# Two mixed-attention transformer blocks on a 256-token, 2048-wide sequence

A Trainium2 kernel in Tile, and a series of changes to it. Each change is traced through the code, then its result is given.

Weight groups stream through "raw" and "wh"/"wl" tiles into matmuls that accumulate in "acc" PSUM tiles (4 slots), with fp32 operands split into a high and a low F32R part. Each finished group runs an evacuation function, and many of these spawn a generator (`na_all`, `fn_task` and others) whose steps are issued between the matmuls of later groups. A `yield` or a `settle` only decides where in the code order a generator's next instructions fall. Activations live in the shared tags "g" (30 slots), "t2" (8 slots) and the PSUM tag "m" (4 slots). Tracked tile accesses order writers and readers across the engines, and tiles of one tag receive their slots in the order of their first writes.

## The inputs

The reference program's inputs, by name, type and shape:

~~~text
x: float32 [1, 256, 2048]
mem: float32 [1, 256, 2048]
norm_mix_g: float32 [1, 2048]
w_in: float32 [1, 2048, 6160]
dn_conv_w: float32 [1, 4, 3072]
dn_a_log: float32 [1, 8]
dn_dt_bias: float32 [1, 8]
dn_norm_g: float32 [1, 128]
cf_dw_w: float32 [1, 31, 1024]
cf_dw_b: float32 [1, 1024]
cf_ln_g: float32 [1, 1024]
cf_ln_b: float32 [1, 1024]
w_out: float32 [1, 2048, 2048]
norm_xa_g: float32 [1, 2048]
norm_mem_g: float32 [1, 2048]
xa_wq: float32 [1, 2048, 2048]
xa_wk: float32 [1, 2048, 2048]
xa_wv: float32 [1, 2048, 2048]
xa_wo: float32 [1, 2048, 2048]
norm_mlp_g: float32 [1, 2048]
mlp_w1: float32 [1, 2048, 8192]
mlp_w2: float32 [1, 8192, 2048]
norm_final_g: float32 [2048]
c_2: float32 [1, 2048]
ctx_2: float32 [1, 256, 2048]
c_ctx_2: float32 [2048]
w_mod_2: float32 [1, 2048, 12288]
b_mod_2: float32 [1, 12288]
g_attn_2: float32 [1, 2048]
g_ffn_2: float32 [1, 2048]
w_in_2: float32 [1, 2048, 3136]
g_q_2: float32 [1, 512]
w_uq_2: float32 [1, 512, 1536]
g_kv_2: float32 [1, 512]
w_ukv_2: float32 [1, 512, 2048]
na_rpb_2: float32 [1, 4, 15, 31]
w_fnet_2: float32 [1, 4, 128, 128]
w_out_2: float32 [1, 2048, 2048]
w_up_2: float32 [1, 2048, 11264]
conv_w_2: float32 [1, 3, 11264]
conv_b_2: float32 [1, 11264]
w_down_2: float32 [1, 5632, 2048]
g_final_2: float32 [2048]
~~~

## The kernel

This version passes the check below. Parts that the changes do not touch are left out, as marked.

~~~python
import math
from collections import deque
from contextlib import ExitStack, nullcontext
from functools import partial
import numpy as np
import concourse.bass as bass
import concourse.tile as tile
from concourse import mybir
from concourse._compat import with_exitstack
F32 = mybir.dt.float32
F32R = mybir.dt.float32r
AF = mybir.ActivationFunctionType
ALU = mybir.AluOpType
AX = mybir.AxisListType
P = 128
D = 2048
T = 256
KT = D // P
EPS = 1e-6
NEG = -1.0e30
MEM_EARLY = 8
NH_DN = 8
NH_XA = 4
NH_MLA = 8
NH_NA = 4
VEC = {}
# ... lines 27 to 33 left out
NVEC = _n
PACK = {
# ... lines 36 to 46 left out
DEBUG = None
def dump(nc, name, ap):
    if DEBUG is not None and name in DEBUG:
        nc.gpsimd.dma_start(DEBUG[name], ap)
class KSet:
    def __init__(self, n):
        self.t = [None] * ((n + 1) // 2)
        self.ready = [False] * n
    def both(self, k):
        return self.t[k // 2][:, k % 2]
    def part(self, k, i):
        return self.t[k // 2][:, k % 2, i]
class Group:
# ... lines 60 to 67 left out
    def __init__(self, engine, cost, at):
        self.engine, self.cost, self.at = engine, cost, at
        self.t = 0.0
    def __getattr__(self, name):
        fn = getattr(self.engine, name)
        def issue(*a, **k):
            self.t = max(self.t, self.at()) + self.cost(name, *a, **k)
            return fn(*a, **k)
# ... lines 76 to 80 left out
        def columns(ap):
            return math.prod(ap.shape[1:])
        def pe(name, *a, **k):
            r = k["rhs"] if name == "matmul" else a[-1]
            return columns(r) / 2.4 * (1 if r.dtype != F32 else 4 if name == "matmul" else 2)
# ... lines 86 to 90 left out
        def act(name, o, *a, **k):
            return 220 + columns(o) / 1.4
# ... lines 93 to 95 left out
class Sched:
    AHEAD = 2
    LOAD = 4
    ROOM = (1500.0, 2500.0)
    BACK = 100
    FRONT = 0
    EARLY, LATE = 5000.0, 2000.0
# ... lines 103 to 109 left out
    def spawn(self, g, delay=1):
        def later():
            if delay:
                yield from self.settle(delay)
            yield from g
        self.sides.append(later())
    def settle(self, least=1, more=500.0):
        t = max(self.nc.vector.t, self.nc.scalar.t, self.nc.tensor.t if more > 500 else 0) + more
        while least > 0 or (self.nc.tensor.t < t and not self.forced):
            least -= 1
            yield
# ... lines 121 to 146 left out
    def load(self, gc):
# ... lines 148 to 150 left out
        raw = self.wp.tile([P, g.kc, g.cw], F32, name="raw", tag="raw", bufs=5)
        self.nc.sync.dma_start(raw, g.ap[g.c, (g.r0 + i) // g.kc])
        return raw
    def split(self, gc, raw):
        with self.priority(self.FRONT):
            return self.split1(gc, raw)
    def split1(self, gc, raw):
# ... lines 158 to 160 left out
        if g.kind == "hl":
            hl = self.wp.tile([P, g.kc, 2 * g.cw], F32R, name="wh", tag="wh", bufs=4)
            h, l = hl[:, :, :g.cw], hl[:, :, g.cw:]
        else:
            hl = None
            h = self.wp.tile([P, g.kc, g.cw], F32R, name="wh", tag="wh", bufs=4)
            l = self.wp.tile([P, g.kc, g.cw], F32R, name="wl", tag="wl", bufs=4)
# ... lines 168 to 170 left out
    def run(self, groups):
# ... lines 172 to 179 left out
        def evac():
            while ended:
                nc.lag = self.LATE
                ended.pop()()
                nc.lag = self.EARLY
        nl = ns = 0
        pt = None
        for ci, (g, (i, n)) in enumerate(todo):
# ... lines 188 to 209 left out
            if i == 0:
                pt = [self.psa.tile([P, 512], F32, name="acc", tag="acc", bufs=4) for _ in range(1 if g.kind == "hl" else 2)]
# ... lines 212 to 243 left out
def tile_two_blocks(ctx: ExitStack, tc: tile.TileContext, I: dict, out: bass.AP):
    nc = Core(tc.nc)
    B = {n: (I[n], cw, kc) for n, (_, _, _, cw, kc) in PACK.items()}
    cp = ctx.enter_context(tc.tile_pool(name="cp", bufs=1))
    wp = ctx.enter_context(tc.tile_pool(name="wp", bufs=1))
    gp = ctx.enter_context(tc.tile_pool(name="gp", bufs=1))
    psa = ctx.enter_context(tc.tile_pool(name="psa", bufs=1, space=bass.MemoryType.PSUM))
    drp = ctx.enter_context(tc.tile_pool(name="drp", bufs=2, space=bass.MemoryType.DRAM))
    sc = Sched(nc, wp, psa)
    groups = []
    def G(shape, dt=F32, name="g"):
        return gp.tile(shape, dt, name=name, tag="g", bufs=30)
    def T2(shape, dt=F32, name="t2"):
        return gp.tile(shape, dt, name=name, tag="t2", bufs=8)
    def M(name="m"):
        return psa.tile([P, 512], F32, name=name, tag="m", bufs=4)
    def C(shape, name, dt=F32):
        return cp.tile(shape, dt, name=name, tag=name)
    done = set()
    fins = {}
    def budget():
        if len(sc.bg) > 1:
            return 1000.0 if (0, 0) in qkv else 450.0
        return 600.0 if 1 not in done else 900.0 if 4 not in done else 350.0
# ... lines 268 to 281 left out
    nc.gpsimd.memset(nhalf, -0.5)
    def pin(i):
        tc.keep_in_program_order(i)
    def V(name, j, n=1):
        o, w = VEC[name]
        return vec[:, o + j:o + j + n]
    def transpose(o, i):
        nc.tensor.transpose(o, i, ident)
    uid = [0]
    def small(n, name):
        uid[0] += 1
        return C([P, n], f"{name}{uid[0]}")
    def rstd(ss, n, dim, name):
        v = small(n, name + "v")
        r = small(n, name)
        nc.vector.tensor_scalar(out=v, in0=ss, scalar1=1.0 / dim, scalar2=EPS, op0=ALU.mult, op1=ALU.add)
        nc.gpsimd.tensor_tensor(out=r, in0=v, in1=nhalf[:, :n], op=ALU.pow)
        return r
    def sumsq(src, acc):
        junk = T2([P, 512], name="junk")
        return nc.scalar.activation(junk[:, :src.shape[-1]], src, AF.Square, accum_out=acc)
    def kslot(ks, j):
        p = j // 2
        if ks.t[p] is None:
            ks.t[p] = G([P, 2, 2, T], F32R, "kt")
        return ks.t[p][:, :, 0], ks.t[p][:, :, 1]
    def split(src, H, L):
        nc.scalar.activation(H, src, AF.Copy)
        nc.vector.tensor_tensor(out=L, in0=src, in1=H.bitcast(F32), op=ALU.subtract)
    def ktiles(ks, j, n, src, scale=None, bias=None, func=None):
        for a0 in range(0, n, 2):
            H, L = kslot(ks, j + a0)
            m = M("tp")
            mv = m.rearrange("p (a t) -> p a t", a=2)
            for a in range(2):
                for tt in range(2):
                    transpose(mv[:, a, tt * P:(tt + 1) * P], src(tt, a0 + a))
            if scale is None:
                split(mv, H, L)
            elif bias is None:
                for a in range(2):
                    g = scale(j + a0 + a)
                    nc.scalar.activation(H[:, a], mv[:, a], AF.Copy, scale=g)
                    nc.vector.scalar_tensor_tensor(out=L[:, a], in0=mv[:, a], scalar=g,
                                                   in1=H[:, a].bitcast(F32), op0=ALU.mult, op1=ALU.subtract)
            else:
                tmp = T2([P, 2, T], name="ktmp")
                for a in range(2):
                    nc.scalar.activation(tmp[:, a], mv[:, a], func or AF.Identity,
                                         scale=scale(j + a0 + a), bias=bias(j + a0 + a))
                split(tmp, H, L)
            ks.ready[j + a0] = ks.ready[j + a0 + 1] = True
            yield
    def fm_load(name, g):
        t = G([P, 4, T], name="fm")
        nc.sync.dma_start(t, I[name][g])
        return t
    def fm_ktiles(ks, j, src, scale, bias=None):
        for a0 in (0, 2):
            H, L = kslot(ks, j + a0)
# ... lines 342 to 358 left out
    def wsum(pt, dst):
        tmp = T2([P, 2, T], name="wtmp")
        for a, p in enumerate(pt):
            nc.scalar.activation(tmp[:, a], p[:, T:], AF.Copy)
            nc.vector.tensor_tensor(out=dst[:, a], in0=p[:, :T], in1=tmp[:, a], op=ALU.add)
    def evac(pt, dst, scale=None):
        for tt in range(2):
            if scale is None:
                nc.scalar.activation(dst[:, tt], pt[tt], AF.Copy)
            else:
                nc.scalar.activation(dst[:, tt], pt[tt], AF.Copy, scale=scale[:, tt:tt + 1])
# ... lines 370 to 446 left out
        def load(g):
            fm[g] = fm_load("xT", g)
        def tiles(g):
            for _ in fm_ktiles(xk, 4 * g, fm[g], lambda j: V("norm_mix_g", j)):
                pass
# ... lines 452 to 486 left out
    def evac_ba(pt):
        raw = T2([16, 2, T], name="baT")
        hlsum(pt[0], 16, 64, raw[:, 0], raw[:, 1])
        sc.spawn(ba_task(raw[:, 0]))
# ... lines 491 to 500 left out
        def v28(name):
            return small(16, name).rearrange("p (t n) -> p t n", t=2)
# ... lines 503 to 546 left out
    def bc(v, hg, c):
        return v[:, c, 4 * hg:4 * hg + 4].rearrange("p (h o) -> p h o", o=1).broadcast_to([P, 4, P])
# ... lines 549 to 605 left out
    def delta_task(hg):
# ... lines 607 to 623 left out
        DT = G([P, 2, 4, P], name="DT")
# ... lines 625 to 633 left out
        AT, QK = G([P, 2, 4, P], name="AT"), G([P, 2, 4, P], name="QK")
# ... lines 635 to 644 left out
        def level(lv):
            E_ = G([P, 2, 4, P], name="E")
# ... lines 647 to 649 left out
        ad, xd, yd = (drp.tile([8, 8, 16, 16], F32, name=n) for n in ("ad", "xd", "yd"))
        blk = lambda t, b: t.rearrange("p c h k -> p (c h) k")[16 * b:16 * b + 16, :, 16 * b:16 * b + 16]
        yield from sc.settle()
        for b in range(8):
            nc.sync.dma_start(ad[:, b].rearrange("c s k -> s c k"), blk(AT, b))
        X, Y = G([P, 2, 4, P], name="X"), G([P, 2, 4, P], name="Y")
        nc.gpsimd.memset(X, 0.0)
        nc.gpsimd.memset(Y, 0.0)
        yield from sc.settle(1, 7000.0)
        Ai, Xi, Yi, Wi = (T2([64, 16, 16], name=n) for n in ("Ai", "Xi", "Yi", "Wi"))
        nc.sync.dma_start(Ai.rearrange("p s k -> p (s k)"), ad.rearrange("c b s k -> (c b) (s k)"))
        nc.vector.tensor_copy(Xi, eye16)
        yield from sc.settle(1, 5000.0)
# ... lines 663 to 672 left out
        for src, d, dst in ((Xi, xd, X), (Yi, yd, Y)):
            nc.sync.dma_start(d.rearrange("c b s k -> (c b) (s k)"), src.rearrange("p s k -> p (s k)"))
        yield from sc.settle(1, 5000.0)
        for d, dst in ((xd, X), (yd, Y)):
            for b in range(8):
                nc.sync.dma_start(blk(dst, b), d[:, b].rearrange("c s k -> s c k"))
        En = level(4)
        yield from sc.settle(1, 10000.0)
        for lv in range(4, 7):
            E_ = En
            Pm = G([P, 2, 4, P], name="Pm")
            for c in range(2):
                m = M("pe")
                for h in range(4):
                    nc.tensor.matmul(m[:, h * P:(h + 1) * P], lhsT=E_[:, c, h], rhs=X[:, c, h], start=True, stop=True)
                nc.scalar.activation(Pm[:, c], m.rearrange("p (h d) -> p h d", h=4), AF.Copy)
            if lv < 6:
                En = level(lv + 1)
            yield from sc.settle()
            for c in range(2):
                if lv < 6:
                    m = M("dx")
                    for h in range(4):
                        nc.tensor.matmul(m[:, h * P:(h + 1) * P], lhsT=Y[:, c, h], rhs=Pm[:, c, h], start=True, stop=True)
                m2 = M("dy")
                for h in range(4):
                    nc.tensor.matmul(m2[:, h * P:(h + 1) * P], lhsT=Pm[:, c, h], rhs=Y[:, c, h], start=True, stop=True)
                if lv < 6:
                    nc.vector.tensor_tensor(out=X[:, c], in0=X[:, c], in1=m.rearrange("p (h d) -> p h d", h=4), op=ALU.subtract)
                nc.vector.tensor_tensor(out=Y[:, c], in0=Y[:, c], in1=m2.rearrange("p (h d) -> p h d", h=4), op=ALU.subtract)
            yield from sc.settle()
        vn = G([P, 2, 4, P], name="vn")
        m = M("u0")
        for h in range(4):
            nc.tensor.matmul(m[:, h * P:(h + 1) * P], lhsT=Y[:, 0, h], rhs=vb[:, 0, h], start=True, stop=True)
        nc.scalar.activation(vn[:, 0], m.rearrange("p (h d) -> p h d", h=4), AF.Copy)
        wT, qdT = G([P, 4, P], name="wT"), G([P, 4, P], name="qdT")
        m = M("wt")
        for h in range(4):
            nc.tensor.matmul(m[:, h * P:(h + 1) * P], lhsT=kbg[:, h], rhs=Y[:, 1, h], start=True, stop=True)
        nc.scalar.activation(wT, m.rearrange("p (h d) -> p h d", h=4), AF.Copy)
        m = M("qd")
        for h in range(4):
            transpose(m[:, h * P:(h + 1) * P], qdec[:, h])
        nc.vector.tensor_copy(qdT, m.rearrange("p (h d) -> p h d", h=4))
        yield from sc.settle()
        S1 = G([P, 4, P], name="S1")
        m = M("s1")
        for h in range(4):
            nc.tensor.matmul(m[:, h * P:(h + 1) * P], lhsT=kdec[:, h], rhs=vn[:, 0, h], start=True, stop=True)
        nc.scalar.activation(S1, m.rearrange("p (h d) -> p h d", h=4), AF.Copy)
        yield from sc.settle()
        m = M("u1")
        for h in range(4):
            nc.tensor.matmul(m[:, h * P:(h + 1) * P], lhsT=Y[:, 1, h], rhs=vb[:, 1, h], start=True, stop=False)
            nc.tensor.matmul(m[:, h * P:(h + 1) * P], lhsT=wT[:, h], rhs=S1[:, h], start=False, stop=True)
        nc.scalar.activation(vn[:, 1], m.rearrange("p (h d) -> p h d", h=4), AF.Copy)
        yield from sc.settle()
        o = G([P, 2, 4, P], name="o")
        ss = small(8, "oss").rearrange("p (t n) -> p t n", t=2)
        for c in range(2):
            m = M("oo")
            for h in range(4):
                if c == 1:
                    nc.tensor.matmul(m[:, h * P:(h + 1) * P], lhsT=qdT[:, h], rhs=S1[:, h], start=True, stop=False)
                nc.tensor.matmul(m[:, h * P:(h + 1) * P], lhsT=QK[:, c, h], rhs=vn[:, c, h], start=c == 0, stop=True)
            nc.scalar.activation(o[:, c], m.rearrange("p (h d) -> p h d", h=4), AF.Copy)
        yield from sc.settle()
        osq = G([P, 2, 4, P], name="osq")
        nc.gpsimd.tensor_tensor(out=osq, in0=o, in1=o, op=ALU.mult)
        for c in range(2):
            nc.vector.tensor_reduce(out=ss[:, c], in_=osq[:, c], axis=AX.X, op=ALU.add)
        ro = rstd(ss.rearrange("p t n -> p (t n)"), 8, P, "ro").rearrange("p (t n) -> p t n", t=2)
        dump(nc, f"o{hg}", o)
        yield from sc.settle(1, 3000.0)
        while hg not in zt:
            yield
        z = zt[hg]
        for c in range(2):
            for h in range(4):
                nc.vector.scalar_tensor_tensor(out=o[:, c, h], in0=o[:, c, h], scalar=ro[:, c, h:h + 1],
                                               in1=z[:, c, h * P:(h + 1) * P], op0=ALU.mult, op1=ALU.mult)
        yield from sc.settle()
        yield from ktiles(wok, 4 * hg, 4, lambda tt, a: o[:, tt, a], scale=lambda j: V("dn_norm_g", 0))
    glu = {}
    cfm = {}
    def evac_glu_b(i):
        def f(pt):
            s = T2([P, 2, T], name="gsig")
            wsum(pt, s)
            sc.spawn(glu_b_task(i, s), 0)
        return f
# ... lines 765 to 772 left out
    def evac_glu_a(i):
        def f(pt):
            x = T2([P, 2, T], name="glx")
            wsum(pt, x)
            sc.spawn(glu_a_task(i, x), 0)
# ... lines 778 to 802 left out
    def ln_task():
        tok = [G([P, 2, 512], name="ctok") for _ in range(2)]
        bs = small(24, "bs").rearrange("p (t g s) -> p t g s", t=2, g=2)
        for i in range(2):
            for tt in range(2):
                m = M("ln")
                for a in range(4):
                    transpose(m[:, a * P:(a + 1) * P], cfm[i][:, a, tt * P:(tt + 1) * P])
                nc.scalar.activation(tok[i][:, tt], m, AF.Copy)
                nc.vector.bn_stats(bs[:, tt, i], tok[i][:, tt])
                yield
        mv = small(4, "mv").rearrange("p (t s) -> p t s", t=2)
        for tt in range(2):
            nc.vector.bn_aggr(mv[:, tt], bs[:, tt].rearrange("p g s -> p (g s)"))
        v, r = small(2, "lnv"), small(2, "lnr")
        nc.vector.tensor_scalar(out=v, in0=mv[:, :, 1], scalar1=EPS, scalar2=None, op0=ALU.add)
        nc.gpsimd.tensor_tensor(out=r, in0=v, in1=nhalf[:, :2], op=ALU.pow)
        yield
        for i in range(2):
            for tt in range(2):
                nc.vector.tensor_scalar(out=tok[i][:, tt], in0=tok[i][:, tt], scalar1=mv[:, tt, 0:1], scalar2=r[:, tt:tt + 1],
                                        op0=ALU.subtract, op1=ALU.mult)
        yield from sc.settle()
        for i in range(2):
            yield from ktiles(wok, 8 + 4 * i, 4, lambda tt, a: tok[i][:, tt, a * P:(a + 1) * P],
                              scale=lambda j: V("cf_ln_g", j - 8), bias=lambda j: V("cf_ln_b", j - 8), func=AF.Silu)
    kall = list(range(16))
    def wh(W, c, ks, evac):
        return Group(W, 0, c, ks, kall, evac, kind="wh")
    for i in range(4):
        groups.append(wh(B["w_glu"], 4 + i, xk, evac_glu_b(i)))
        groups.append(wh(B["w_glu"], i, xk, evac_glu_a(i)))
    for hg in range(2):
        for w in range(3):
            for half in range(2):
                groups.append(wh(B["w_qkv"], w * 4 + hg * 2 + half, xk, evac_qkv(w, hg, half)))
            if hg == 0 and w == 0:
                groups.append(Group(B["w_ba"], 0, 0, xk, kall, evac_ba, kind="hl"))
    for hg in range(2):
        groups.append(Group(B["w_z"], 0, hg, xk, kall, evac_z(hg)))
    mk = KSet(16)
    def norm_load(src, ks, gain, bias, name):
        tl, fm = [], []
        ssq = small(8, name + "s").rearrange("p (t n) -> p t n", t=2)
        for g in range(4):
            tg = G([P, 2, 512], name=name)
            nc.sync.dma_start(tg, I[src][:, g * 512:(g + 1) * 512].rearrange("(t p) n -> p t n", p=P))
            tl.append(tg)
        yield
# ... lines 852 to 859 left out
        yield from sc.settle()
        rb = T2([P, 1, T], name=name + "b")
        along_tokens(r, rb[:, 0])
        for g in range(4):
            nc.vector.tensor_tensor(out=fm[g], in0=fm[g], in1=rb.broadcast_to([P, 4, T]), op=ALU.mult)
            yield from fm_ktiles(ks, 4 * g, fm[g], gain, bias)
    kT, vtok, T_ = {}, {}, {}
    def evac_feat(name, store, key, half, then=None):
# ... lines 868 to 877 left out
    def evac_parts(store, key, half):
        def f(pt):
            if half == 0:
                T_["parts", id(store), key] = KSet(4)
            x = T2([P, 2, T], name="fx")
            wsum(pt, x)
            split(x, *kslot(T_["parts", id(store), key], 2 * half))
            if half == 1:
                store[key] = T_["parts", id(store), key]
        return f
    def evac_keep(name, store, key):
        def f(pt):
            tok = G([P, 2, 512], name=name)
            evac(pt, tok)
            store[key] = tok
        return f
    for h in range(4):
        for half in range(2):
            groups.append(wh(B["xa_wk"], h * 2 + half, mk, evac_feat("kT", kT, h, half)))
        if h == 0:
            groups[-2].early = (MEM_EARLY, lambda: sc.spawn(norm_load("mem", mk, lambda j: V("norm_mem_g", j), None, "mem")))
    for h in range(4):
        groups.append(Group(B["xa_wv"], 0, h, mk, kall, evac_keep("vt", vtok, h)))
    res = [None] * 4
    h1k, h2k = KSet(16), KSet(16)
    def load_res():
        st["mod"] = True
        for g in range(4):
            res[g] = G([P, 2, 512], name="res")
            nc.sync.dma_start(res[g], I["x"][:, g * 512:(g + 1) * 512].rearrange("(t p) n -> p t n", p=P))
    def evac_res(g, ks, gname, ssq, key):
        def f(pt):
# ... lines 910 to 926 left out
    def softmax(src, scale, e):
        n = len(src)
        mx, nb, sm, rs = (gp.tile([P, 2], F32, name=x, tag=x, bufs=6) for x in ("mx", "nb", "sme", "rse"))
        for a in range(n):
            nc.vector.tensor_reduce(out=mx[:, a:a + 1], in_=src[a], axis=AX.X, op=ALU.max)
        if isinstance(scale, float):
            nc.vector.tensor_scalar(out=nb[:, :n], in0=mx[:, :n], scalar1=-scale, scalar2=None, op0=ALU.mult)
        else:
            nc.vector.scalar_tensor_tensor(out=nb[:, :n], in0=mx[:, :n], scalar=-1.0, in1=scale, op0=ALU.mult, op1=ALU.mult)
        yield from sc.settle()
        for a in range(n):
            nc.scalar.activation(e[:, a], src[a], AF.Exp, bias=nb[:, a:a + 1],
                                 scale=scale if isinstance(scale, float) else scale[:, a:a + 1], accum_out=sm[:, a:a + 1])
        yield from sc.settle()
        nc.vector.reciprocal(rs[:, :n], sm[:, :n])
        for a in range(n):
            nc.vector.tensor_scalar(out=e[:, a], in0=e[:, a], scalar1=rs[:, a:a + 1], scalar2=None, op0=ALU.mult)
        yield from sc.settle()
# ... lines 945 to 1025 left out
    def mlp1(s):
        for g in range(8):
            groups.append(wh(B["mlp_w1"], s * 8 + g, h2k, evac_relu(segk[s], 2 * g)))
    def mlp2(s):
        for g in range(4):
            groups.append(Group(B["mlp_w2"], s * 16, g, segk[s], kall, evac_w2(g, s == 3)))
# ... lines 1032 to 1034 left out
    def brow(name, g):
        b = T2([P, 512], name="brw")
        nc.scalar.dma_start(b, I[name][g * 512:(g + 1) * 512].partition_broadcast(P))
        return b
    def norm_mod(ss4, key, ks, scale, bias):
        ss = small(2, key + "s")
        nc.vector.tensor_reduce(out=ss, in_=ss4, axis=AX.X, op=ALU.add)
# ... lines 1042 to 1062 left out
    def evac_low(ks, gname, key):
        def f(pt):
            tok = G([P, 2, 512], name=key)
            ss = small(2, key + "s")
            evac(pt, tok)
            for tt in range(2):
                sumsq(tok[:, tt], ss[:, tt:tt + 1])
            st[key] = rstd(ss, 2, 512, key)
            sc.spawn(ktiles(ks, 0, 4, lambda tt, a: tok[:, tt, a * P:(a + 1) * P], scale=lambda j: V(gname, j)))
        return f
    kr = []
    def load_rope():
        if "cos" not in T_:
            t = C([P, 2, 2, 64], "rope")
            pin(nc.sync.dma_start(t, I["rope"]))
            T_["cos"], T_["sin"] = t[:, 0], t[:, 1]
    def rope(dst, src, tt, tmp):
# ... lines 1080 to 1089 left out
    def kr_task(raw):
# ... lines 1091 to 1106 left out
        kh, kl = kr[0][:, 0, :T], kr[0][0:64, 1, :T]
        nc.scalar.activation(kh, m[:, :T], AF.Copy)
        nc.vector.tensor_tensor(out=kl, in0=m[0:64, :T], in1=kh[0:64].bitcast(F32), op=ALU.subtract)
        T_["krx"] = True
        yield
    def evac_kr(isx):
        def f(pt):
            raw = T2([64, 2, T], name="krw")
            hlsum(pt[0], 64, 64, raw[:, 0], raw[:, 1])
            if isx:
                sc.spawn(kr_task(raw[:, 0]))
                return
            kr.append(G([P, 2, 512], F32R, name="kr"))
            kh, kl = kr[0][:, 0, T:], kr[0][0:64, 1, T:]
            for c in range(2):
                nc.scalar.activation(kh[64 * c:64 * (c + 1)], raw[:, 0], AF.Copy)
            nc.vector.tensor_tensor(out=kl, in0=raw[:, 0], in1=kh[0:64].bitcast(F32), op=ALU.subtract)
            T_["krc"] = True
        return f
    qnT, knT, vn_ = {}, {}, {}
    def evac_vn(x):
        def f(pt):
            vn_[x] = [G([P, 2, 512], F32R, name="vn") for _ in range(2)]
            for tt in range(2):
                split(pt[tt], vn_[x][0][:, tt], vn_[x][1][:, tt])
            if x == "x":
                sc.spawn(na_all())
        return f
    for isx, ks in ((False, hck), (True, hk)):
        x = "x" if isx else "c"
        low = lambda: Group(B["w_ckv"], 0, 0, ks, kall, evac_low(ckvk if isx else ckvck, "g_kv", "rkv" + x))
        if not isx:
            groups.append(low())
            groups[-1].early = (16, lambda: (sc.need_mod(1), sc.spawn(norm_load("ctx", hck, lambda j: modc[:, 1, j:j + 1], lambda j: modc[:, 0, j:j + 1], "ctx"))))
            groups.append(Group(B["w_kr"], 0, 0, ks, kall, evac_kr(isx), kind="hl"))
        else:
            for half in range(2):
                groups.append(wh(B["w_qkn"], half, ks, evac_parts(qnT, 0, half)))
            groups.append(Group(B["w_vf"], 0, 1, ks, kall, lambda pt: evac_f(pt)))
        for half in range(2):
            groups.append(wh(B["w_qkn"], 2 + half, ks, evac_parts(knT, x, half)))
        groups.append(Group(B["w_vf"], 0, 0, ks, kall, evac_vn(x)))
        if isx:
            groups.append(low())
            groups.append(Group(B["w_kr"], 0, 0, ks, kall, evac_kr(isx), kind="hl"))
            groups.append(Group(B["w_cq"], 0, 0, ks, kall, evac_low(cqk, "g_q", "rq")))
    def need_mod(w):
        n = 0
        while w not in done:
            n += 1
            assert n < 20000
            sc.bgstep(1500.0)
            sc.forced = True
            sc.step()
            sc.forced = False
    sc.need_mod = need_mod
# ... lines 1163 to 1165 left out
    def evac_ukv(x, i):
        def f(pt):
            if i not in knp:
                knp[i] = [G([P, 2, 512], F32R, name="knp") for _ in range(2)]
                kv[i] = [G([P, 4, 2, P], F32R, name="kv") for _ in range(2)]
                T_[("kn", i)] = 0
            kt = T2([P, 2, 2, P], name="kt" + x)
            r = st["rkv" + x]
            o = 0 if x == "x" else 2
            for tt in range(2):
                pv = pt[tt].rearrange("p (h k d) -> p k h d", h=2, k=2)
                g = r[:, tt:tt + 1]
                nc.scalar.activation(kt[:, tt], pv[:, 0], AF.Copy, scale=g)
                nc.scalar.activation(kv[i][0][:, o + tt], pv[:, 1], AF.Copy, scale=g)
                nc.vector.scalar_tensor_tensor(out=kv[i][1][:, o + tt], in0=pv[:, 1], scalar=g,
                                               in1=kv[i][0][:, o + tt].bitcast(F32), op0=ALU.mult, op1=ALU.subtract)
            sc.spawn(kn_task(x, i, kt))
        return f
    def kn_task(x, i, kt):
        m = M("tp")
        mv = m.rearrange("p (a t) -> p a t", a=2)
        for a in range(2):
            for tt in range(2):
                transpose(mv[:, a, tt * P:(tt + 1) * P], kt[:, tt, a])
        o = slice(0, 256) if x == "x" else slice(256, 512)
        split(mv, knp[i][0][:, :, o], knp[i][1][:, :, o])
        T_[("kn", i)] += 1
# ... lines 1193 to 1200 left out
    def uq_task(i, tok):
        rp = T2([P, 2, 2, 2, 64], name="rp")
        tmp = T2([P, 2, 64], name="rtmp")
        tv = tok.rearrange("p t (h d) -> p t h d", h=2)
        for tt in range(2):
            rope(rp[:, tt, :, 0], tv[:, tt, :, 128:192], tt, tmp)
        nc.vector.tensor_copy(rp[:, :, :, 1], rp[:, :, :, 0])
        q = G([P, 2, 2, T], F32R, name="q")
        rs = T2([P, 2, T], F32R, name="qr")
        rh = T2([P, 2, T], F32R, name="qrh")
        yield from sc.settle()
        m, m2 = M("tp"), M("tp2")
        mv, m2v = m.rearrange("p (a t) -> p a t", a=2), m2.rearrange("p (a t) -> p a t", a=2)
        for a in range(2):
            for tt in range(2):
                transpose(mv[:, a, tt * P:(tt + 1) * P], tv[:, tt, a, 0:P])
                transpose(m2v[:, a, tt * P:(tt + 1) * P], rp[:, tt, a].rearrange("p c d -> p (c d)"))
        split(mv, q[:, 0], q[:, 1])
        nc.scalar.activation(rs[0:64], m2v[0:64], AF.Copy)
        nc.scalar.activation(rh[64:P], m2v[64:P], AF.Copy)
        nc.vector.tensor_tensor(out=rs[64:P], in0=m2v[64:P], in1=rh[64:P].bitcast(F32), op=ALU.subtract)
        yield from sc.settle()
# ... lines 1223 to 1229 left out
    def mla_head(i, a, q, rs):
        kH, kL = knp[i]
        ms = [M("ms") for _ in range(2)]
        for tt in range(2):
            t = slice(tt * P, (tt + 1) * P)
            for j, (x, k) in enumerate(((q[:, 0, a, t], kH[:, a]), (q[:, 0, a, t], kL[:, a]), (q[:, 1, a, t], kH[:, a]),
                                        (rs[:, a, t], kr[0][:, 0]), (rs[0:64, a, t], kr[0][0:64, 1]))):
                nc.tensor.matmul(ms[tt], lhsT=x, rhs=k, start=j == 0, stop=j == 4)
        yield
        e = G([P, 2, 512], name="me")
        yield from softmax(ms, 192 ** -0.5, e)
        pH, pL = (G([P, 4, T], F32R, name=n) for n in ("mpH", "mpL"))
        for tt in range(2):
            m = M("mt")
            mv = m.rearrange("p (k t) -> p k t", k=4)
            for kt in range(4):
                transpose(mv[:, kt], e[:, tt, kt * P:(kt + 1) * P])
            t = slice(tt * P, (tt + 1) * P)
            split(mv, pH[:, :, t], pL[:, :, t])
        yield from sc.settle()
        m = M("mo")
        for j in range(12):
            kt, p = j // 3, j % 3
            nc.tensor.matmul(m[:, :T], lhsT=kv[i][p == 1][:, kt, a], rhs=(pL if p == 2 else pH)[:, kt], start=j == 0, stop=j == 11)
        H, L = kslot(w2k, 2 * i)
        split(m[:, :T], H[:, a], L[:, a])
        w2k.ready[2 * i + a] = True
        yield
    def na_task(h):
        while 0 not in qnT or "x" not in knT or "c" not in knT or "x" not in vn_ or "c" not in vn_:
            yield
        bias = T2([P, 2, T], name="nab")
        nc.gpsimd.dma_start(bias, I["na_bias"][h].rearrange("(t p) n -> p t n", p=P))
        yield
        ms = [M("ns") for _ in range(2)]
        for tt in range(2):
            t = slice(tt * P, (tt + 1) * P)
            for x, o in (("x", 0), ("c", 256)):
                for j, (a, b) in enumerate(((0, 0), (0, 1), (1, 0))):
                    nc.tensor.matmul(ms[tt][:, o:o + 256], lhsT=qnT[0].part(h, a)[:, t], rhs=knT[x].part(h, b), start=j == 0, stop=j == 2)
        yield
        e = G([P, 2, 512], name="ne")
        for tt in range(2):
            nc.vector.scalar_tensor_tensor(out=e[:, tt, 0:256], in0=ms[tt][:, 0:256], scalar=P ** -0.5, in1=bias[:, tt], op0=ALU.mult, op1=ALU.add)
            nc.scalar.activation(e[:, tt, 256:512], ms[tt][:, 256:512], AF.Copy, scale=P ** -0.5)
        yield from sc.settle()
        yield from softmax([e[:, tt] for tt in range(2)], 1.0, e)
        pH, pL = (G([P, 4, T], F32R, name=n) for n in ("npH", "npL"))
        for tt in range(2):
            m = M("nt")
            mv = m.rearrange("p (k t) -> p k t", k=4)
            for kt in range(4):
                transpose(mv[:, kt], e[:, tt, kt * P:(kt + 1) * P])
            t = slice(tt * P, (tt + 1) * P)
            split(mv, pH[:, :, t], pL[:, :, t])
        yield from sc.settle()
        m = M("no")
        for j in range(12):
            kt, p = j // 3, j % 3
            v = vn_["x" if kt < 2 else "c"][p == 1]
            nc.tensor.matmul(m[:, :T], lhsT=v[:, kt % 2, h * P:(h + 1) * P], rhs=(pL if p == 2 else pH)[:, kt], start=j == 0, stop=j == 11)
        H, L = kslot(w2k, 8 + h - h % 2)
        split(m[:, :T], H[:, h % 2], L[:, h % 2])
        w2k.ready[8 + h] = True
        yield
    def na_all():
        for h in range(4):
            while h > 1 and not w2k.ready[8 + h - 2]:
                yield
            sc.spawn(na_task(h))
            for _ in range(4):
                yield
    def evac_f(pt):
        tok = G([P, 2, 512], name="ftok")
        evac(pt, tok)
        sc.spawn(fn_task(tok))
    def fn_task(tok):
        cw = G([P, 6, P], name="dftc")
        dc, wf = cw[:, 0:2], cw[:, 2:6]
        nc.sync.dma_start(dc, I["dft_c"])
        nc.sync.dma_start(wf, I["w_fnet"].rearrange("g c d -> c g d"))
        yield from sc.settle(1, 4000.0)
        m1 = G([P, 2, 4, P], name="m1")
        for b in range(2):
            m = M("fm")
            for g in range(4):
                nc.tensor.matmul(m[:, g * P:(g + 1) * P], lhsT=dc[:, b], rhs=wf[:, g], start=True, stop=True)
            nc.scalar.activation(m1[:, b], m.rearrange("p (g d) -> p g d", g=4), AF.Copy)
        dl = G([P, 2, 512], name="dftl")
        pin(nc.sync.dma_start(dl, I["dft_l"]))
        yield from sc.settle(1, 4000.0)
        for g in range(4):
            m = M("fa")
            for tt in range(2):
                nc.tensor.matmul(m, lhsT=tok[:, tt, g * P:(g + 1) * P], rhs=dl[:, tt], start=tt == 0, stop=tt == 1)
            a = T2([P, 2, T], name="fat")
            nc.scalar.activation(a, m.rearrange("p (a t) -> p a t", a=2), AF.Copy)
            yield
            m = M("fo")
            for b in range(2):
                nc.tensor.matmul(m[:, :T], lhsT=m1[:, b, g], rhs=a[:, b], start=b == 0, stop=b == 1)
            H, L = kslot(w2k, 12 + g - g % 2)
            split(m[:, :T], H[:, g % 2], L[:, g % 2])
            w2k.ready[12 + g] = True
            yield
    ss5 = C([P, 2, 4], "ss5")
    h3k = KSet(16)
    def evac_gate(g, which, ssq, fin):
        def f(pt):
            if which == 2 and g == 3 and ssq is not None:
                st["gt2"] = True
            need_mod(which)
            gt = gts[which][g // 2][:, g % 2]
            for tt in range(2):
                tmp = T2([P, 512], name="gtmp")
                nc.vector.tensor_tensor(out=tmp, in0=pt[tt], in1=gt, op=ALU.mult)
                nc.vector.tensor_tensor(out=res[g][:, tt], in0=res[g][:, tt], in1=tmp, op=ALU.add)
# ... lines 1347 to 1353 left out
    def mid_norm():
        while 4 not in done:
            yield
        yield from norm_mod(ss5, "r5", h3k, lambda j: modv[:, 3, j:j + 1], lambda j: modv[:, 2, j:j + 1])
    k4 = list(range(4))
    for i in range(4):
        groups.append(Group(B["w_ukv"], 0, i, ckvck, k4, evac_ukv("c", i)))
        groups.append(Group(B["w_ukv"], 0, i, ckvk, k4, evac_ukv("x", i)))
        groups.append(Group(B["w_uq"], 0, i, cqk, k4, evac_uq(i)))
        groups.append(Group(B["w_out_2"], 8, i, w2k, list(range(8, 16)), evac_gate(i, 2, None, None)))
    for g in range(4):
        groups.append(Group(B["w_out_2"], 0, g, w2k, list(range(8)), evac_gate(g, 2, ss5, mid_norm)))
    upt = {}
    def evac_up(i, isgate, ks, j):
        def f(pt):
            x = T2([P, 2, T], name="ux")
            wsum(pt, x)
            sc.spawn(up_task(i, x, isgate, ks, j))
        return f
    def up_task(i, x, isgate, ks, j):
        u = T2([P, 2, T], name="ug" if isgate else "uv")
        o0 = VEC["conv_w"][0]
        for a in range(2):
            ft = (0 if isgate else 44) + 2 * i + a
            w = [vec[:, o0 + ft * 3 + q:o0 + ft * 3 + q + 1] for q in range(3)]
            nc.scalar.activation(u[:, a], x[:, a], AF.Identity, scale=w[1], bias=V("conv_b", ft))
            nc.vector.scalar_tensor_tensor(out=u[:, a, 1:], in0=x[:, a, :T - 1], scalar=w[0], in1=u[:, a, 1:], op0=ALU.mult, op1=ALU.add)
            nc.vector.scalar_tensor_tensor(out=u[:, a, :T - 1], in0=x[:, a, 1:], scalar=w[2], in1=u[:, a, :T - 1], op0=ALU.mult, op1=ALU.add)
# ... lines 1382 to 1399 left out
    def finish():
# ... lines 1401 to 1403 left out
        for g in range(4):
            nc.vector.tensor_scalar(out=og[g][:, 0], in0=og[g][:, 0], scalar1=r[:, 0:1], scalar2=None, op0=ALU.mult)
            nc.scalar.activation(og[g][:, 1], og[g][:, 1], AF.Copy, scale=r[:, 1:2])
            nc.sync.dma_start(out[:, g * 512:(g + 1) * 512].rearrange("(t p) n -> p t n", p=P), og[g])
        yield
    def gain(g):
# ... lines 1410 to 1413 left out
    def ff2(s):
        a, b = segs[s]
        last = s == len(segs) - 1
        for g in range(4):
            groups.append(Group(B["w_down"], 2 * a, g, dk[s], list(range(2 * (b - a))),
                                evac_gate(g, 5, ss6 if last else None, finish if last else None)))
    for f in ((ff1, 0), (ff1, 1), (ff2, 0), (ff1, 2), (ff2, 1), (ff1, 3), (ff2, 2), (ff2, 3)):
# ... lines 1421 to 1427 left out
def layout(inputs):
    f = {k: np.asarray(v) for k, v in inputs.items()}
    c = np.ascontiguousarray
    def fm(v):
        return v.reshape(-1, P).T
    parts = {
        "norm_mix_g": fm(f["norm_mix_g"][0]), "norm_xa_g": fm(f["norm_xa_g"][0]), "norm_mem_g": fm(f["norm_mem_g"][0]),
        "norm_mlp_g": fm(f["norm_mlp_g"][0]), "g_attn": fm(f["g_attn_2"][0]), "g_ffn": fm(f["g_ffn_2"][0]),
        "cf_ln_g": fm(f["cf_ln_g"][0]), "cf_ln_b": fm(f["cf_ln_b"][0]), "cf_dw_b": fm(f["cf_dw_b"][0]),
        "cf_dw_w": f["cf_dw_w"][0].T.reshape(8, P, 31).transpose(1, 0, 2).reshape(P, -1),
        "dn_conv_w": f["dn_conv_w"][0].T.reshape(24, P, 4).transpose(1, 0, 2).reshape(P, -1),
        "dn_norm_g": fm(f["dn_norm_g"][0]), "g_q": fm(f["g_q_2"][0]), "g_kv": fm(f["g_kv_2"][0]),
        "b_mod": fm(f["b_mod_2"][0]),
        "conv_w": f["conv_w_2"][0].T.reshape(88, P, 3).transpose(1, 0, 2).reshape(P, -1),
        "conv_b": fm(f["conv_b_2"][0]), "c": fm(f["c_2"][0]), "c_ctx": fm(f["c_ctx_2"]),
    }
    vec = np.concatenate([parts[n] for n in VEC], axis=1)
    A = {"vec": c(vec), "x": c(f["x"][0]), "mem": c(f["mem"][0]), "ctx": c(f["ctx_2"][0])}
    for n, s in (("w_fnet", "w_fnet_2"), ("dn_a_log", "dn_a_log"), ("dn_dt_bias", "dn_dt_bias")):
        A[n] = c(f[s][0])
    for n, (s, c0, c1, cw, kc) in PACK.items():
        w = f[s][0][:, c0:c1]
        w = w.reshape(w.shape[0] // (kc * P), kc, P, (c1 - c0) // cw, cw).transpose(3, 0, 2, 1, 4)
        A[n] = c(w.reshape(w.shape[0], w.shape[1], P, kc * cw))
    A["b_mod"] = c(f["b_mod_2"])
    A["norm_final_g"], A["g_final"] = c(f["norm_final_g"]), c(f["g_final_2"])
    for n in ("x", "mem", "ctx"):
        A[n + "T"] = c(A[n].T.reshape(4, 4, P, T).transpose(0, 2, 1, 3))
    i = np.arange(P)
    A["ident"] = np.eye(P, dtype=np.float32)
    A["eye16"] = np.ascontiguousarray(np.broadcast_to(np.eye(16, dtype=np.float32), (64, 16, 16)))
    A["upper"] = (i[:, None] <= i[None, :]).astype(np.float32)
    A["dmask"] = np.where(i[:, None] <= i[None, :], 0.0, NEG).astype(np.float32)
    lm = np.zeros((P, 3, P), np.float32)
    for lv in range(3):
        b = 16 << lv
        lm[:, lv] = ((i[:, None] // (2 * b) == i[None, :] // (2 * b)) & (i[None, :] % (2 * b) >= b) & (i[:, None] % (2 * b) < b))
    A["lmask"] = lm
    pos = np.arange(T)
    fr = 10000.0 ** (-np.arange(16, dtype=np.float64) / 16)
    ar, ac = (pos // 64)[:, None] * fr, (pos % 64)[:, None] * fr
    cos = np.concatenate([np.cos(ar), np.cos(ar), np.cos(ac), np.cos(ac)], 1)
    sin = np.concatenate([-np.sin(ar), np.sin(ar), -np.sin(ac), np.sin(ac)], 1)
    A["rope"] = c(np.stack([cos, sin]).reshape(2, 2, P, 64).transpose(2, 0, 1, 3).astype(np.float32))
    t = np.arange(T)
    ang = 2 * np.pi * (np.outer(t, t) % T) / T
    A["dft_l"] = c(np.concatenate([np.cos(ang), np.sin(ang)], 1).reshape(2, P, 512).transpose(1, 0, 2).astype(np.float32))
    ch = np.arange(P)
    ang = 2 * np.pi * (np.outer(ch, ch) % P) / P
    nrm = 1.0 / math.sqrt(T * P)
    A["dft_c"] = c(np.stack([np.cos(ang) * nrm, -np.sin(ang) * nrm]).transpose(1, 0, 2).astype(np.float32))
    r, w = pos // 64, pos % 64
    lo = np.clip(w - 8, 0, 48)
    inside = (w[None, :] >= lo[:, None]) & (w[None, :] < lo[:, None] + 16)
    ri = r[None, :] - r[:, None] + 7
    ci = np.clip(w[None, :] - w[:, None] + 15, 0, 30)
    rpb = f["na_rpb_2"][0]
    A["na_bias"] = c(np.where(inside[None], rpb[:, ri, ci], np.float32(NEG)).astype(rpb.dtype))
    return A
def kernel(**inputs):
    import concourse.bacc as _bacc
    import concourse.tile as _tile
    from concourse.bass_utils import run_bass_kernel_spmd as _run
    nc = _bacc.Bacc("TRN2", target_bir_lowering=False, num_devices=1)
    arrays = {f"in_{n}": a for n, a in layout(inputs).items()}
    aps = {n[3:]: nc.dram_tensor(n, a.shape, mybir.dt.from_np(a.dtype), kind="ExternalInput").ap() for n, a in arrays.items()}
    out = nc.dram_tensor("out_0", (T, D), F32, kind="ExternalOutput").ap()
    with _tile.TileContext(nc, schedule_with_timeline_sim=True) as tc:
        tile_two_blocks(tc, aps, out)
    r = _run(nc, [arrays], core_ids=[0])
    return r.results[0]["out_0"].reshape(1, T, D)
~~~

## The check

Each version is built for the chip and then run in the instruction-level simulator with its race detector on. The run must end, and the outputs must be finite and agree with the reference within bounds. A version can fail by a data race (a PSUM bank conflict among them), a semaphore race, a deadlock, NaN or inf, wrong values, a read of memory that it has not written, or a refusal by the build. The simulator fills memory that was never written with NaN and refuses most reads of bytes that still belong to an earlier tile. Tile gives a tile its slot at its first write; tiles of one tag take their slots in the order in which the code first writes them, while other ready work may be reordered; a deadlock over slots is found when the kernel is built.

## Change 1, to the kernel above

~~~diff
--- before.py
+++ after.py
@@ -1304,20 +1304,20 @@
         evac(pt, tok)
         sc.spawn(fn_task(tok))
     def fn_task(tok):
-        cw = G([P, 6, P], name="dftc")
-        dc, wf = cw[:, 0:2], cw[:, 2:6]
-        nc.sync.dma_start(dc, I["dft_c"])
-        nc.sync.dma_start(wf, I["w_fnet"].rearrange("g c d -> c g d"))
-        yield from sc.settle(1, 4000.0)
-        m1 = G([P, 2, 4, P], name="m1")
+        dl = G([P, 2, 512], name="dftl")
+        dc = T2([P, 2, P], name="dftc")
+        wf = T2([P, 4, P], name="wf")
+        nc.scalar.dma_start(dl, I["dft_l"])
+        nc.scalar.dma_start(dc, I["dft_c"])
+        nc.scalar.dma_start(wf, I["w_fnet"].rearrange("g c d -> c g d"))
+        yield
+        m1 = [T2([P, 4, P], name="m1"), T2([P, 4, P], name="m2")]
         for b in range(2):
             m = M("fm")
             for g in range(4):
                 nc.tensor.matmul(m[:, g * P:(g + 1) * P], lhsT=dc[:, b], rhs=wf[:, g], start=True, stop=True)
-            nc.scalar.activation(m1[:, b], m.rearrange("p (g d) -> p g d", g=4), AF.Copy)
-        dl = G([P, 2, 512], name="dftl")
-        pin(nc.sync.dma_start(dl, I["dft_l"]))
-        yield from sc.settle(1, 4000.0)
+            nc.scalar.activation(m1[b], m.rearrange("p (g d) -> p g d", g=4), AF.Copy)
+        yield
         for g in range(4):
             m = M("fa")
             for tt in range(2):
@@ -1327,7 +1327,7 @@
             yield
             m = M("fo")
             for b in range(2):
-                nc.tensor.matmul(m[:, :T], lhsT=m1[:, b, g], rhs=a[:, b], start=b == 0, stop=b == 1)
+                nc.tensor.matmul(m[:, :T], lhsT=m1[b][:, g], rhs=a[:, b], start=b == 0, stop=b == 1)
             H, L = kslot(w2k, 12 + g - g % 2)
             split(m[:, :T], H[:, g % 2], L[:, g % 2])
             w2k.ready[12 + g] = True
@@ -1492,7 +1492,7 @@
     arrays = {f"in_{n}": a for n, a in layout(inputs).items()}
     aps = {n[3:]: nc.dram_tensor(n, a.shape, mybir.dt.from_np(a.dtype), kind="ExternalInput").ap() for n, a in arrays.items()}
     out = nc.dram_tensor("out_0", (T, D), F32, kind="ExternalOutput").ap()
-    with _tile.TileContext(nc, schedule_with_timeline_sim=True) as tc:
+    with _tile.TileContext(nc) as tc:
         tile_two_blocks(tc, aps, out)
     r = _run(nc, [arrays], core_ids=[0])
     return r.results[0]["out_0"].reshape(1, T, D)
~~~

In `fn_task` the constant loads move to the scalar queue and are issued together, `dc`, `wf` and a split `m1` become `T2` tiles, plain yields replace the settles, and the timeline-simulation scheduling option is dropped. Two things are to be checked: whether the eight "t2" buffers suffice while `m1` is held through the `g` loop, and whether the unpinned `dl` load gets its "g" slot without a circular wait.

`dc` and `wf` are read only by the eight `fm` matmuls, and the two `m1` tiles are read by the `fo` matmuls of all four `g`. That is four "t2" slots until the `fm` matmuls are over and two afterwards, with one `fat` tile needed at a time. An `evac_parts` running alongside adds `fx` and `wtmp`, which its own `wsum` and `split` free. Together these need at most 4 + 1 + 2 slots, and there are 8.

When `dl` is written, "g" holds 8 tiles of `hk`, 2 each of `ckvck`, `knT["c"]`, `qnT` and the context `vn`, 1 `kr`, 2 gate tiles and 4 `res`: 23. `hck` is gone, because the `evac_f` accumulators need "acc" slots that the context groups had to give back. `tok` and `dl` make 25, the two `w2k` tiles 27, and the two `knT["x"]` tiles written meanwhile 29. The `fa` loop that releases `tok` and `dl` needs these, the `w2k` tiles, `m1`, "m" slots and `fat`, and by this count the slot of `dl` waits for nothing in it. Tracked accesses hold each matmul for its load, without a pin.

Verdict: it passes the check.

Result: the version passed the check.

## Change 2, to the kernel above

~~~diff
--- before.py
+++ after.py
@@ -700,7 +700,7 @@
                 if lv < 6:
                     nc.vector.tensor_tensor(out=X[:, c], in0=X[:, c], in1=m.rearrange("p (h d) -> p h d", h=4), op=ALU.subtract)
                 nc.vector.tensor_tensor(out=Y[:, c], in0=Y[:, c], in1=m2.rearrange("p (h d) -> p h d", h=4), op=ALU.subtract)
-            yield from sc.settle()
+            yield
         vn = G([P, 2, 4, P], name="vn")
         m = M("u0")
         for h in range(4):
@@ -715,19 +715,19 @@
         for h in range(4):
             transpose(m[:, h * P:(h + 1) * P], qdec[:, h])
         nc.vector.tensor_copy(qdT, m.rearrange("p (h d) -> p h d", h=4))
-        yield from sc.settle()
+        yield
         S1 = G([P, 4, P], name="S1")
         m = M("s1")
         for h in range(4):
             nc.tensor.matmul(m[:, h * P:(h + 1) * P], lhsT=kdec[:, h], rhs=vn[:, 0, h], start=True, stop=True)
         nc.scalar.activation(S1, m.rearrange("p (h d) -> p h d", h=4), AF.Copy)
-        yield from sc.settle()
+        yield
         m = M("u1")
         for h in range(4):
             nc.tensor.matmul(m[:, h * P:(h + 1) * P], lhsT=Y[:, 1, h], rhs=vb[:, 1, h], start=True, stop=False)
             nc.tensor.matmul(m[:, h * P:(h + 1) * P], lhsT=wT[:, h], rhs=S1[:, h], start=False, stop=True)
         nc.scalar.activation(vn[:, 1], m.rearrange("p (h d) -> p h d", h=4), AF.Copy)
-        yield from sc.settle()
+        yield
         o = G([P, 2, 4, P], name="o")
         ss = small(8, "oss").rearrange("p (t n) -> p t n", t=2)
         for c in range(2):
~~~

In `delta_task` four settles, from the end of the `lv` loop body to the copy into `vn[:, 1]`, become single yields, so the following steps may be issued sooner. Two things are to be checked: whether each matmul on `Y`, `vn`, `wT` or `S1` waits for the write it reads, and whether `S1` and `o` find "g" slots in the new first-write order.

`settle` issues no instruction; by default it yields once and then until the PE clock stands 500 ns past the later of the vector and scalar clocks, unless `forced` is set. The task's own order stays. Vector writes `Y` before the `u0`, `wt` and `u1` matmuls read it; Scalar writes `vn[:, 0]`, `wT` and `S1` before `s1` and `u1` read them. Each pair is a tracked access of one tile, so the matmul gets a wait whatever the distance in the code.

The "g" requests keep their order `vn`, `wT`, `qdT`, `S1`, `o`. At `lv` 6 no new level is made, and `E_`, `X` and `Pm` have their last reads, three slots for the first three requests. `S1` follows the last reads of `kbg` and `qdec`, and moving earlier puts fewer tiles of other tasks in front of it. For `o`, the `oo` matmuls fill two of four "m" tiles without needing `o`. They are the last readers of `QK`, `vn`, `qdT` and `S1`, so four "g" slots come back for one request. Neither request waits on something behind itself.

Verdict: it passes the check.

Result: the version passed the check.

## Change 3, on top of change 1

~~~diff
--- before.py
+++ after.py
@@ -1142,11 +1142,11 @@
         else:
             for half in range(2):
                 groups.append(wh(B["w_qkn"], half, ks, evac_parts(qnT, 0, half)))
-            groups.append(Group(B["w_vf"], 0, 1, ks, kall, lambda pt: evac_f(pt)))
         for half in range(2):
             groups.append(wh(B["w_qkn"], 2 + half, ks, evac_parts(knT, x, half)))
         groups.append(Group(B["w_vf"], 0, 0, ks, kall, evac_vn(x)))
         if isx:
+            groups.append(Group(B["w_vf"], 0, 1, ks, kall, lambda pt: evac_f(pt)))
             groups.append(low())
             groups.append(Group(B["w_kr"], 0, 0, ks, kall, evac_kr(isx), kind="hl"))
             groups.append(Group(B["w_cq"], 0, 0, ks, kall, evac_low(cqk, "g_q", "rq")))
@@ -1261,26 +1261,24 @@
         bias = T2([P, 2, T], name="nab")
         nc.gpsimd.dma_start(bias, I["na_bias"][h].rearrange("(t p) n -> p t n", p=P))
         yield
-        ms = [M("ns") for _ in range(2)]
         for tt in range(2):
+            m = M("ns")
             t = slice(tt * P, (tt + 1) * P)
             for x, o in (("x", 0), ("c", 256)):
                 for j, (a, b) in enumerate(((0, 0), (0, 1), (1, 0))):
-                    nc.tensor.matmul(ms[tt][:, o:o + 256], lhsT=qnT[0].part(h, a)[:, t], rhs=knT[x].part(h, b), start=j == 0, stop=j == 2)
-        yield
-        e = G([P, 2, 512], name="ne")
-        for tt in range(2):
-            nc.vector.scalar_tensor_tensor(out=e[:, tt, 0:256], in0=ms[tt][:, 0:256], scalar=P ** -0.5, in1=bias[:, tt], op0=ALU.mult, op1=ALU.add)
-            nc.scalar.activation(e[:, tt, 256:512], ms[tt][:, 256:512], AF.Copy, scale=P ** -0.5)
-        yield from sc.settle()
-        yield from softmax([e[:, tt] for tt in range(2)], 1.0, e)
-        pH, pL = (G([P, 4, T], F32R, name=n) for n in ("npH", "npL"))
-        for tt in range(2):
+                    nc.tensor.matmul(m[:, o:o + 256], lhsT=qnT[0].part(h, a)[:, t], rhs=knT[x].part(h, b), start=j == 0, stop=j == 2)
+            yield
+            s = T2([P, 1, 512], name="nsc")
+            nc.vector.scalar_tensor_tensor(out=s[:, 0, 0:256], in0=m[:, 0:256], scalar=P ** -0.5, in1=bias[:, tt], op0=ALU.mult, op1=ALU.add)
+            nc.vector.tensor_scalar(out=s[:, 0, 256:512], in0=m[:, 256:512], scalar1=P ** -0.5, scalar2=None, op0=ALU.mult)
+            yield from sc.settle()
+            yield from softmax([s[:, 0]], 1.0, s)
             m = M("nt")
             mv = m.rearrange("p (k t) -> p k t", k=4)
             for kt in range(4):
-                transpose(mv[:, kt], e[:, tt, kt * P:(kt + 1) * P])
-            t = slice(tt * P, (tt + 1) * P)
+                transpose(mv[:, kt], s[:, 0, kt * P:(kt + 1) * P])
+            if tt == 0:
+                pH, pL = (G([P, 4, T], F32R, name=n) for n in ("npH", "npL"))
             split(mv, pH[:, :, t], pL[:, :, t])
         yield from sc.settle()
         m = M("no")
@@ -1492,7 +1490,7 @@
     arrays = {f"in_{n}": a for n, a in layout(inputs).items()}
     aps = {n[3:]: nc.dram_tensor(n, a.shape, mybir.dt.from_np(a.dtype), kind="ExternalInput").ap() for n, a in arrays.items()}
     out = nc.dram_tensor("out_0", (T, D), F32, kind="ExternalOutput").ap()
-    with _tile.TileContext(nc) as tc:
+    with _tile.TileContext(nc, schedule_with_timeline_sim=True) as tc:
         tile_two_blocks(tc, aps, out)
     r = _run(nc, [arrays], core_ids=[0])
     return r.results[0]["out_0"].reshape(1, T, D)
~~~

The `evac_f` group moves behind the `evac_vn` group, `na_task` handles scores and softmax one `tt` at a time in a `T2` tile `s`, and timeline-simulation scheduling returns. Two things are to be checked: whether the eight "t2" buffers cover `nab`, `nsc` and `fn_task`'s tiles together without a circular wait, and whether `pH` and `pL` keep their slots until both halves are written and read.

Two live `na_task`s hold `nab` and `nsc` each, four "t2" slots, and `fn_task` adds `dc`, `wf` and two `m1` tiles: eight. `dc` and `wf` return after the `fm` matmuls, before `fat`. Tag "t2" starts no circle.

`pH` and `pL` are first written at `tt == 0` and stay until the "no" matmuls, after the second half. "g" also holds `hk` 8, `ckvck` 2, `qnT` and both `knT` 6, `vn` 4, `kr` 1, gates 2 and `res` 4: 27. With `tok`, `pH` and `pL` of `na_task(0)` that is 30, and `dl` is the thirty-first.

`fn_task` reaches `M("fa")` two yields after `dl`, while `na_task(0)` passes four settles before its second `M("nt")`. In tag "m", "fa" therefore comes first, and it reads `dl`. The second "nt", the second `split` and "no" wait behind it, so `pH` and `pL` are never released. `na_task(1)` reaches its `tt` 1 scores only after its own "nt", so the first `qnT` and `knT` tiles stay, and the second ones stay for `na_task(2)` and `na_task(3)`, which come behind the "no" of `na_task(0)`. `hk` waits for `w_cq`, whose accumulators wait behind an `evac_low` tile queued after `dl`. No slot comes back.

Verdict: it deadlocks.

Result: the version deadlocked.

~~~text
DeadlockException: Deadlock detected!
Tile dftl_16004 (needed by I-16007, InstDMACopy from kernel.py::75) is waiting for a slot of tag 'g' of pool 'gp' (bufs=30); all of that tag's slots are held by ftok_15955, gt_12058, gt_12059, kr_14708, kt_14483, kt_14513, kt_14551, kt_14583, kt_14630, kt_14655, kt_14666, kt_14712, kt_14723, kt_14755, kt_14852, kt_14964, kt_15271, kt_15382, kt_15494, kt_15610, npH_15990, npL_15991, res_5023, res_5025, res_5027, res_5029, vn_15145, vn_15146, vn_15782, vn_15783.
Tile acc_16297 (needed by I-16301, InstMatmult from kernel.py::75) is waiting for a slot of tag 'acc' (without tag= or offset=, a tile's tag is its name) of pool 'psa' (bufs=4); all of that tag's slots are held by acc_15941, acc_15942, acc_16231, acc_16296.
[cut]
~~~
